# A change to a kernel

A Trainium2 kernel in raw Bass. Each change is traced through the code before it is run; then its result is given, and at the end why.

## The inputs

From the reference program:

~~~python
D_MODEL = 1024
BATCH = 1
SEQ = 512
DEPTH = 2
POOL_WIDTH = D_MODEL // 4
FOURIER_WIDTH = D_MODEL // 4
ATTN_WIDTH = D_MODEL // 2
POOL_WINDOWS = (2, 4, 8, 16)
N_POOL_GROUPS = len(POOL_WINDOWS)
POOL_GROUP_DIM = POOL_WIDTH // N_POOL_GROUPS
N_FOURIER_GROUPS = 4
FOURIER_GROUP_DIM = FOURIER_WIDTH // N_FOURIER_GROUPS
ATTN_HEADS = 4
ATTN_HEAD_DIM = ATTN_WIDTH // (2 * ATTN_HEADS)
ATTN_V_DIM = 2 * ATTN_HEAD_DIM
Q_BLOCK = 128
D_FF = 2816
IN_COLS = POOL_WIDTH + FOURIER_WIDTH + 3 * ATTN_WIDTH
NORM_EPS = 1e-6
HEAD_DIM = 64
N_HEADS_MOBA = 6
N_HEADS_DIL = 6
N_HEADS_MEM = 4
D_MOBA = N_HEADS_MOBA * HEAD_DIM
D_DIL = N_HEADS_DIL * HEAD_DIM
D_MEM = N_HEADS_MEM * HEAD_DIM
D_MIX = D_MOBA + D_DIL + D_MEM
D_IN = 4 * D_MOBA + 4 * D_DIL + 2 * D_MEM
N_MEM = 256
MOBA_BLOCK = 256
MOBA_TOPK = 3
MOBA_Q_CHUNK = 32
DIL_PATTERNS = ((128, 1), (512, 4), (2048, 16))
ROPE_THETA = 10000.0
EPS = 1e-6
_drawn_inputs = setup_inputs
def setup_inputs(seed=0):
    out = dict(first_inputs(seed))
    for name, value in second_inputs(seed + 1).items():
        if name != "x":
            out[name + "_2"] = value
    return out
def setup_inputs(seed=0):
    import zlib
    import numpy as np
    out = dict(_drawn_inputs(seed))
    spreads = {}
    factors = {'mem_2': 2.718, 'norm_g_2': 8.0, 'mem_norm_g_2': 8.0, 'qk_g_2': 8.0}
    for name, (base, spread) in spreads.items():
        noise = np.random.default_rng([zlib.crc32(name.encode()), seed]).standard_normal(out[name].shape)
        drawn = base * np.exp(spread * noise) if base else spread * noise
        out[name] = __import__('jax').numpy.asarray(drawn.astype(out[name].dtype))
    for name, factor in factors.items():
        out[name] = (out[name] * factor).astype(out[name].dtype)
    return out
~~~

## The kernel

This version passes the check below. Parts that the changes do not touch are left out, as marked.

~~~python
from contextlib import ExitStack
import math
import numpy as np
import concourse.bass as bass
from concourse import mybir
F32 = mybir.dt.float32
F32R = mybir.dt.float32r
ALU = mybir.AluOpType
ACT = mybir.ActivationFunctionType
AX_X = mybir.AxisListType.X
P = 128
D = 1024
T = 512
KB = D // P
TB = T // P
LAYERS = 2
FF = 2816
FB = FF // P
PANEL = 2048
EPS = 1e-6
MASKED = -1e30
UP_PANELS = FB
DOWN_PANELS = FB // 2
FFN_PANELS = UP_PANELS + DOWN_PANELS
MIX_PANELS = 12
OUT_PANELS = 4
LAYER1_PANELS = 2 * FFN_PANELS + MIX_PANELS + OUT_PANELS
GROUPS = 8
LAYER2_PANELS = 2 * GROUPS + OUT_PANELS
BASE2 = LAYERS * LAYER1_PANELS
ALL_PANELS = BASE2 + LAYERS * LAYER2_PANELS
SPARE_PANELS = 2
DOWN_ORDER = [4, 5, 6, 7, 0, 1, 2, 3]
DONE_ORDER = [0, 1, 4, 5, 6, 7, 2, 3]
SUM_BANK = 4
HEADS1 = 4
UNITS1 = HEADS1 * TB
SLOPES = [2.0 ** (-8.0 * (i + 1) / HEADS1) for i in range(HEADS1)]
PAD = 8
WINDOWS = (2, 4, 8, 16)
TOE = 2 * T - P
G_FFN1, G_MIX, G_FFN2, G_POOL, G_HEAD, G_KEEP, G_LAM, NV1 = 0, 8, 16, 24, 26, 30, 31, 32
G_NORM, G_MEM, G_QK, NV2 = 0, 8, 16, 32
C_ID, C_MEAN, C_HALF, C_HEAD, C_ROT = range(5)
NC = 5 * P + 1
MIX_ORDER = (
# ... lines 47 to 56 left out
MIX_UNITS = [(kind, c, i % 4, ends) for i, (kind, c, ends) in enumerate(MIX_ORDER)]
NORMED = "afqkv"
NU = len(MIX_UNITS)
NORMED_BEFORE = [sum(u[0] in NORMED for u in MIX_UNITS[:i]) for i in range(NU + 1)]
READY_BEFORE = [sum(u[3] is None for u in MIX_UNITS[:i]) for i in range(NU + 1)]
READY1 = READY_BEFORE[NU]
UNITS2 = 64
PAIR_UNITS = 2 * TB
class Stage:
    def __init__(self, l, gi, branch):
        self.l, self.gi, self.branch = l, gi, branch
        self.memory = branch is None
        if self.memory:
            self.n, self.widths = 4 * TB, [256] * (4 * TB)
            self.u0, self.heads0 = UNITS2 * l, 16 * l
        else:
            self.n, self.widths = PAIR_UNITS, [P * (b + 1) for _ in range(2) for b in range(TB)]
            self.u0 = UNITS2 * l + 4 * TB + PAIR_UNITS * (gi - 2)
            self.heads0 = 16 * l + 4 + 2 * (gi - 2)
LAG_TR = 3
LAG_OUT = 4
LAG_GATE = 5
def lagged(here, before, s, lag):
    i = s - lag
    if i < 0:
        return (before, before.n + i) if before else None
    return (here, i) if here and i < here.n else None
def run_stages(l, fori, step, producer):
    def stage(here, before, produce):
        for s in range(here.n if here else LAG_GATE + 1):
            step(here, before, s, produce)
# ... lines 88 to 142 left out
def build(nc, x, mem, stream, vecs1, vecs2, final_g, lamv, consts, dist, masks, recip, rope, out):
    ctx = ExitStack()
    with ctx:
        def sb(name, shape, dt=F32, stack=ctx):
            return stack.enter_context(nc.sbuf_tensor(name, shape, dt))
        def sem(name):
            return ctx.enter_context(nc.semaphore(name))
        x_sb = sb("x_sb", [P, KB, T])
        h_hi = sb("h_hi", [P, KB, T], F32R)
        h_lo = sb("h_lo", [P, KB, T], F32R)
        raw = sb("raw", [P, 2, PANEL])
        w_hi = sb("w_hi", [P, 2, PANEL], F32R)
        w_lo = sb("w_lo", [P, 2, PANEL], F32R)
        cst = sb("cst", [P, NC])
        v1_all = sb("v1_all", [P, LAYERS * NV1])
        v1 = sb("v1", [P, NV1])
        v2_all = sb("v2_all", [P, LAYERS * NV2])
        v2 = sb("v2", [P, NV2])
        fin_g = sb("fin_g", [P, KB])
        nlam_all = sb("nlam_all", [P, LAYERS])
        nlam = sb("nlam", [P, 1])
        sq = sb("sq", [P, 2, T])
        ms = sb("ms", [P, 2, T])
        guess = sb("guess", [P, 2, T])
        newt = sb("newt", [P, 2, T])
        hraw = sb("hraw", [P, 2, T])
# ... lines 169 to 175 left out
        def const(i):
            return cst[:, i * P:(i + 1) * P]
# ... lines 178 to 207 left out
        memn = sb("memn", [P, KB, 256], F32, two)
        qk_hi = sb("qk_hi", [P, 2, T], F32R, two)
        qk_lo = sb("qk_lo", [P, 2, T], F32R, two)
        km_hi = sb("km_hi", [P, 2, 256], F32R, two)
        km_lo = sb("km_lo", [P, 2, 256], F32R, two)
        vp_hi = sb("vp_hi", [P, TB, 2, P], F32R, two)
        vp_lo = sb("vp_lo", [P, TB, 2, P], F32R, two)
        vm_hi = sb("vm_hi", [P, 2, 2, 2, P], F32R, two)
        vm_lo = sb("vm_lo", [P, 2, 2, 2, P], F32R, two)
# ... lines 217 to 224 left out
        mh_hi = pt_hi[:].rearrange("p a (b n) -> p (a b) n", b=2)
        mh_lo = pt_lo[:].rearrange("p a (b n) -> p (a b) n", b=2)
        ps = ctx.enter_context(nc.psum_tensor("ps", [P, 8, 512], F32))
# ... lines 228 to 230 left out
        in_two = sem("in_two")
# ... lines 232 to 237 left out
        sum_step = sem("sum_step")
        guess_ready = sem("guess_ready")
        h_ready = sem("h_ready")
        h_hi_ready = sem("h_hi_ready")
        rstd_ready = sem("rstd_ready")
        rstd_turned = sem("rstd_turned")
        gate_in = sem("gate_in")
        gate_up_out = sem("gate_up_out")
        v1_ready = sem("v1_ready")
        unit_in = sem("unit_in")
        silu_ready = sem("silu_ready")
        hid_ready = sem("hid_ready")
        out_ready = sem("out_ready")
        lam_mm = sem("lam_mm")
        lam_in = sem("lam_in")
        lam_exp = sem("lam_exp")
        lam_done = sem("lam_done")
        unit_ready = sem("unit_ready")
        unit_hi = sem("unit_hi")
# ... lines 257 to 275 left out
        memh_ready = sem("memh_ready")
        chunk_ready = sem("chunk_ready")
# ... lines 278 to 288 left out
        t_scores, t_max, t_exp, t_att, t_tr, t_thi, t_tlo = (
            sem(f"t_{n}") for n in ("scores", "max", "exp", "att", "tr", "thi", "tlo"))
# ... lines 291 to 295 left out
        def slot(ap, p):
            return ap[:, p % 2, :]
        units1 = [(h, b) for h in range(HEADS1) for b in range(TB)]
        @block.sync
        def _(sp):
# ... lines 301 to 308 left out
            for i in range(KB):
                sp.wait_ge(x_ready, 8 * (3 * LAYERS + 1 + LAYERS) + DONE_ORDER.index(i) + 1)
                sp.dma_start(out[:, i, :], x_sb[:, i, :]).then_inc(stored, 16)
            sp.wait_ge(stored, 16 * KB)
        @block.gpsimd
        def _(gp):
            with gp.Fori(0, (ALL_PANELS + SPARE_PANELS) // 2) as i:
                for s in range(2):
                    gp.wait_ge(hi_split, 2 * i + s + 1)
                    gp.tensor_tensor(w_lo[:, s, :], raw[:, s, :], w_hi[:, s, :].bitcast(F32),
                                     ALU.subtract).then_inc(lo_split, 1)
        @block.tensor
        def _(pe):
            def three(dst, l_hi, l_lo, r_hi, r_lo, first, last):
                pe.matmul(dst, l_hi, r_hi, start=first, stop=False)
                pe.matmul(dst, l_hi, r_lo, start=False, stop=False)
                return pe.matmul(dst, l_lo, r_hi, start=False, stop=last)
            def sum_squares(n):
                pe.wait_ge(x_ready, 8 * n + DONE_ORDER.index(SUM_BANK) + 1)
                for i in range(KB):
                    add_square(n, i)
            def panel(p):
                pe.wait_ge(lo_split, p + 1)
            def add_square(n, i):
                pe.wait_ge(square_ready, 8 * n + i + 1)
                pe.matmul(ps[:, SUM_BANK, :], const(C_MEAN), sq[:, i % 2, :],
                          start=(i == 0), stop=(i == KB - 1)).then_inc(sum_step, 1)
# ... lines 336 to 352 left out
            def up(p, c, s):
                panel(p)
                w = [t[:, s, :].rearrange("p (k g n) -> p k g n", k=KB, g=2) for t in (w_hi, w_lo)]
                for k in range(KB):
                    for g in range(2):
                        mm = three(ps[:, 2 * (c % 2) + g, :], w[0][:, k, g, :], w[1][:, k, g, :],
                                   h_hi[:, k, :], h_lo[:, k, :], k == 0, k == KB - 1)
                mm.then_inc(panel_done, 1)
# ... lines 361 to 376 left out
            def feed_forward(n, F, p0, odd):
                first_panel(n, p0, odd)
                up(p0 + 1, 1, 1 - odd)
                with pe.Fori(1, FB // 2) as i:
                    for c in range(2):
                        pe.wait_ge(gate_up_out, FB * F + 2 * i + c - 1)
                        up(p0 + 2 * i + c, c, (odd + c) % 2)
                pd = p0 + UP_PANELS
                pe.wait_ge(hid_ready, FB * F + 2)
                down(pd, 0, odd % 2, F, first=True)
                with pe.Fori(0, (DOWN_PANELS - 3) // 2) as i:
                    for e in range(2):
                        down(pd + 1 + 2 * i + e, 1 + 2 * i + e, (odd + 1 + e) % 2, F)
                for d in (DOWN_PANELS - 2, DOWN_PANELS - 1):
                    down(pd + d, d, (odd + d) % 2, F, last=(d == DOWN_PANELS - 1))
            def project_out(p0, odd, ready):
                for j in range(OUT_PANELS):
                    panel(p0 + j)
                    w = [t[:, (odd + j) % 2, :].rearrange("p (k g n) -> p k g n", k=KB, g=2) for t in (w_hi, w_lo)]
                    for g in range(2):
                        for k in range(KB):
                            if j == 0 and g == 0:
                                ready(k)
                            mm = three(ps[:, DONE_ORDER[2 * j + g], :], w[0][:, k, g, :], w[1][:, k, g, :],
                                       h_hi[:, k, :], h_lo[:, k, :], k == 0, k == KB - 1)
                        if g == 0:
                            mm.then_inc(out_ready, 1)
                    mm.then_inc(panel_done, 1)
            def mixer1(l, n, p0):
                lo0 = NU * l
                def finish(i, mm):
                    mm.then_inc(unit_ready if MIX_UNITS[i][3] is None else panel_done, 1)
                def free_bank(i):
                    pe.wait_ge(unit_lo, lo0 + i - 3)
                def feature_major(i, j):
                    panel(p0 + j)
                    w = [t[:, (j + 1) % 2, :].rearrange("p (k g n) -> p k g n", k=KB, g=2) for t in (w_hi, w_lo)]
                    for g in range(2):
                        if i + g >= 4:
                            free_bank(i + g)
                        for k in range(KB):
                            mm = three(ps[:, MIX_UNITS[i + g][2], :], w[0][:, k, g, :], w[1][:, k, g, :],
                                       h_hi[:, k, :], h_lo[:, k, :], k == 0, k == KB - 1)
                        finish(i + g, mm)
                    return i + 2
# ... lines 422 to 485 left out
                for s in range(UNITS1 + 6):
                    if s < UNITS1:
                        h, b = units1[s]
                        if s >= 2:
                            pe.wait_ge(s_max, u0 + s - 1)
                        for j in range(2):
                            r, c = slice(64 * j, 64 * j + 64), slice(P * b, P * b + P)
# ... lines 493 to 495 left out
                    if 3 <= s <= UNITS1 + 2:
                        u = s - 3
                        pe.wait_ge(s_att, u0 + u + 1)
                        if u >= 2:
                            pe.wait_ge(s_tlo, u0 + u - 1)
                        for kb in range(TB):
                            mm = pe.transpose(ps[:, 4 + u % 2, P * kb:P * kb + P],
                                              att1[:, u % 2, P * kb:P * kb + P], const(C_ID))
                        mm.then_inc(s_tr, 1)
                    if s >= 4 and (s - 4) % TB == TB - 1 and s - 4 < UNITS1:
                        h = (s - 4) // TB
                        pe.wait_ge(s_tlo, u0 + s - 3)
                        if h:
                            pe.wait_ge(s_oguess, HEADS1 * l + h)
# ... lines 510 to 514 left out
                    if s >= 5 and (s - 5) % TB == TB - 1 and s - 5 < UNITS1:
# ... lines 516 to 519 left out
                        pe.matmul(ps[:, 7 - h % 2, :], const(C_HEAD), sq[:, 0, :],
                                  start=True, stop=True).then_inc(s_osum, 1)
                project_out(p0 + MIX_PANELS, 1,
                            lambda k: pe.wait_ge(s_y, HEADS1 * l + k - 3) if k >= 4 else None)
            def chunk_slices(s):
                return [t[:, s, :].rearrange("p (k g n) -> p k g n", k=KB, g=2) for t in (w_hi, w_lo)]
# ... lines 526 to 541 left out
            def scores(stage, u):
                h, b = u // TB, u % TB
                r, c, w = slice(64 * (h % 2), 64 * (h % 2) + 64), slice(P * b, P * b + P), slice(0, stage.widths[u])
                if stage.memory:
                    k_split = km_hi[r, h // 2, w], km_lo[r, h // 2, w]
                else:
                    k_split = qk_hi[r, 1, w], qk_lo[r, 1, w]
                return three(ps[:, u % 2, w], qk_hi[r, h // 2, c], qk_lo[r, h // 2, c], *k_split, True, True)
# ... lines 550 to 599 left out
            def producer(l, gi, beside):
                G = GROUPS * l + gi
                p = BASE2 + LAYER2_PANELS * l + 2 * gi
                rot0 = 12 * l + 2 * (gi - 2)
                def rotate(j):
                    pe.matmul(ps[:, 6, :], const(C_ROT), xs[:, j, :], start=True, stop=True)
                    pe.matmul(ps[:, 7, :], const(C_HALF), sq[:, j, :], start=True, stop=True).then_inc(hn_mm, 1)
# ... lines 607 to 631 left out
                return step
            def stack2(l):
                n = 3 * LAYERS + 1 + l
                p0 = BASE2 + LAYER2_PANELS * l
                g0 = GROUPS * l
                sum_squares(n)
                for k in range(KB):
                    pe.wait_ge(memh_ready, 8 * l + k + 1)
                mem_group(g0, p0, mh_hi, mh_lo, 256, [lambda: None] * 4)
                pe.wait_ge(v_in, 7 * l + 1)
                for c in range(2):
                    for tb in range(2):
                        mm = pe.transpose(ps[:, 4, 256 * tb + P * c:256 * tb + P * c + P],
                                          hraw[:, c, P * tb:P * tb + P], const(C_ID))
                mm.then_inc(v_tr, 1)
                mem_group(g0 + 1, p0 + 2, h_hi, h_lo, T, [
                    lambda: pe.wait_ge(hn_in, 2 * g0 + 1), lambda: pe.wait_ge(hn_in, 2 * g0 + 2),
                    lambda: pe.wait_ge(hn_ms, 2 * g0 + 2), lambda: None])
                pe.wait_ge(hn_out, g0 + 2)
                pe.wait_ge(v_tlo, 7 * l + 1)
                pe.wait_ge(g_in, 7 * l + 1)
                run_stages(l, pe.Fori, attention_step, producer)
                project_out(p0 + 2 * GROUPS, 0, lambda k: pe.wait_ge(y_ready, 8 * l + k + 1))
            pe.wait_ge(in_small, 16 * 5)
            pe.wait_ge(lam_in, 1)
            pe.matmul(ps[:, 7, 0:4], newt[0:64, 0, 0:P], hraw[0:64, 0, 0:4],
                      start=True, stop=True).then_inc(lam_mm, 1)
            with pe.Fori(0, LAYERS) as l:
                p0 = LAYER1_PANELS * l
# ... lines 661 to 672 left out
        def _(act):
            def split(p, s):
                act.wait_ge(raw_ready[s], 8 * (p - s) + 16)
                act.activation(w_hi[:, s, :], raw[:, s, :], ACT.Copy).then_inc(hi_split, 1)
            def split_after(p, s):
                act.wait_ge(panel_done, p + 1)
                split(p + 2, s)
            def guesses(src, width, done):
                w = slice(0, width)
                act.activation(guess[:, 0, w], src, ACT.Abs_reciprocal_sqrt, bias=eps)
                act.activation(ms[:, 0, w], src, ACT.Identity, bias=eps)
                act.drain()
                act.activation(newt[:, 0, w], guess[:, 0, w], ACT.Square).then_inc(done, 1)
            def pair_guesses(width):
                w = slice(0, width)
                act.activation(guess[:, :, w], ms[:, :, w], ACT.Abs_reciprocal_sqrt)
                act.drain()
                act.activation(newt[:, :, w], guess[:, :, w], ACT.Square).then_inc(hn_guess, 1)
            def norm(n):
                for i, m in enumerate(DONE_ORDER):
                    act.wait_ge(x_ready, 8 * n + i + 1)
                    if i >= 2:
                        act.wait_ge(sum_step, 8 * n + i - 1)
                    act.activation(sq[:, i % 2, :], x_sb[:, m, :], ACT.Square).then_inc(square_ready, 1)
                act.wait_ge(sum_step, 8 * n + 8)
                guesses(ps[:, SUM_BANK, :], T, guess_ready)
            def gained(n, last_panel, odd, h_free):
                gain = G_FFN1 if n[1] == 0 else G_MIX if n[1] == 1 else G_FFN2
                n = n[0]
                def square(i):
                    if i >= 2:
                        act.wait_ge(sum_step, 8 * n + i - 1)
                    act.activation(sq[:, i % 2, :], x_sb[:, DONE_ORDER[i], :], ACT.Square).then_inc(square_ready, 1)
                for i, m in enumerate(DONE_ORDER):
                    act.wait_ge(x_ready, 8 * n + i + 1)
                    if h_free and i < 2:
                        square(i)
                    if h_free and i == 2:
                        act.wait_ge(panel_done, last_panel + 1)
                    if h_free and i == 2:
                        for m2 in DONE_ORDER[:2]:
                            act.activation(h_hi[:, m2, :], x_sb[:, m2, :], ACT.Copy,
                                           scale=v1[:, gain + m2:gain + m2 + 1]).then_inc(h_hi_ready, 1)
                    if i >= 2 or not h_free:
                        act.activation(h_hi[:, m, :], x_sb[:, m, :], ACT.Copy,
                                       scale=v1[:, gain + m:gain + m + 1]).then_inc(h_hi_ready, 1)
                    if not h_free and i < 2:
                        square(i)
                if last_panel is not None:
                    split_after(last_panel, odd)
                for i in range(2, KB):
                    square(i)
                act.wait_ge(sum_step, 8 * n + KB)
                guesses(ps[:, SUM_BANK, :], T, guess_ready)
            def feed_forward(F, p0, odd):
                with act.Fori(0, FB // 2) as i:
                    for e in range(2):
                        split_after(p0 + 2 * i + e, (odd + e) % 2)
                        act.wait_ge(gate_in, FB * F + 2 * i + e + 1)
                        act.activation(hraw[:, e, :], hraw[:, e, :], ACT.Silu).then_inc(silu_ready, 1)
                pd = p0 + UP_PANELS
                with act.Fori(0, (DOWN_PANELS - 1) // 2) as i:
                    for e in range(2):
                        split_after(pd + 2 * i + e, (odd + e) % 2)
            def mixer1(l, p0):
# ... lines 738 to 770 left out
                def head_bias(h):
                    if h >= 2:
                        act.wait_ge(s_max, UNITS1 * l + TB * (h - 1))
                    act.activation(bias[:, h % 2, :], dist_sb[:], ACT.Copy, scale=-SLOPES[h]).then_inc(bias_ready, 1)
# ... lines 775 to 778 left out
                for s in range(UNITS1 + 7):
                    if s < UNITS1:
                        act.wait_ge(s_max, u0 + s + 1)
                        for j in range(2):
                            ins = act.activation(prob1[:, s % 2, j, :], prob1[:, s % 2, j, :], ACT.Exp,
# ... lines 784 to 787 left out
                    if 3 <= s <= UNITS1 + 2:
                        u = s - 3
                        h, b = units1[u]
                        act.wait_ge(s_tr, u0 + u + 1)
                        if b == 0 and h:
                            act.wait_ge(s_o, HEADS1 * l + h)
# ... lines 794 to 806 left out
            def head_norm_in(j, bank, width, gain):
                w = slice(0, width)
                if isinstance(gain, int):
                    g = v2[:, gain:gain + 1]
                else:
                    g = v2[:, bass.ds(gain, 1)]
                act.activation(xs[:, j, w], ps[:, bank, w], ACT.Copy, scale=g)
                act.activation(sq[:, j, w], ps[:, bank, w], ACT.Square).then_inc(hn_in, 1)
            def mean_square(i, j, bank, width):
                w = slice(0, width)
                act.wait_ge(hn_mm, i + 1)
                act.activation(ms[:, j, w], ps[:, bank, w], ACT.Identity, bias=eps).then_inc(hn_ms, 1)
            def attention_step(here, before, s, produce):
                if produce:
                    produce(s)
                if here:
                    w = slice(0, here.widths[s])
                    act.wait_ge(t_max, here.u0 + s + 1)
                    act.activation(prob2[:, s % 2, w], ps[:, s % 2, w] if here.memory else prob2[:, s % 2, w],
                                   ACT.Exp, bias=nmx[:, s % 2, 0:1], accum_out=ssum[:, s % 2, 0:1]).then_inc(t_exp, 1)
                unit = lagged(here, before, s, LAG_TR)
                if unit:
                    stage, u = unit
                    b, kbs = u % TB, stage.widths[u] // P
                    act.wait_ge(t_tr, stage.u0 + u + 1)
                    if b == 0 and (u or not stage.memory):
                        act.wait_ge(t_o, stage.heads0 + u // TB)
# ... lines 834 to 845 left out
            def producer(l, gi, beside):
                G = GROUPS * l + gi
# ... lines 848 to 866 left out
                def gates():
                    act.wait_ge(panel_done, p + 2)
                    if isinstance(gi, int):
                        dst = y[:, gi - 2, :]
                    else:
                        dst = y[:, bass.ds(gi - 2, 1), :]
                    act.activation(dst, ps[:, 7, :], ACT.Silu).then_inc(g_in, 1)
                    split(p + 3, 1)
                step.gates = gates
                return step
            def stack2(l):
                p0 = BASE2 + LAYER2_PANELS * l
                g0 = GROUPS * l
                norm(3 * LAYERS + 1 + l)
                act.wait_ge(chunk_ready, 2 * g0 + 1)
                head_norm_in(0, 0, 256, G_QK)
                act.wait_ge(panel_done, p0 + 1)
                head_norm_in(1, 1, 256, G_QK + 1)
                split(p0 + 2, 0)
                act.wait_ge(h_ready, 8 * (3 * LAYERS + 1 + l))
                mean_square(2 * g0, 0, 5, 256)
                mean_square(2 * g0 + 1, 1, 7, 256)
                act.drain()
                pair_guesses(256)
                act.wait_ge(chunk_ready, 2 * g0 + 2)
                act.activation(hraw[:, 0, 0:256], ps[:, 2, 0:256], ACT.Copy)
                act.wait_ge(panel_done, p0 + 2)
                act.activation(hraw[:, 1, 0:256], ps[:, 3, 0:256], ACT.Copy).then_inc(v_in, 1)
                split(p0 + 3, 1)
                act.wait_ge(v_tr, 7 * l + 1)
                for h in range(2):
                    ins = act.activation(
                        vm_hi[:, :, :, h, 64 * h:64 * h + 64],
                        ps[:, 4, :].rearrange("p (t c n) -> p t c n", t=2, c=2)[:, :, :, 64 * h:64 * h + 64], ACT.Copy)
                ins.then_inc(v_thi, 1)
                act.wait_ge(chunk_ready, 2 * g0 + 3)
                act.wait_ge(hn_out, g0 + 1)
                head_norm_in(0, 0, T, G_QK + 2)
                act.wait_ge(panel_done, p0 + 3)
                head_norm_in(1, 1, T, G_QK + 3)
                split(p0 + 4, 0)
                mean_square(2 * g0 + 2, 0, 5, T)
                mean_square(2 * g0 + 3, 1, 7, T)
                act.drain()
                pair_guesses(T)
                act.wait_ge(chunk_ready, 2 * g0 + 4)
                act.activation(y[:, 6, :], ps[:, 2, :], ACT.Silu)
                act.wait_ge(panel_done, p0 + 4)
                act.activation(y[:, 7, :], ps[:, 3, :], ACT.Silu).then_inc(g_in, 1)
                split(p0 + 5, 1)
                run_stages(l, act.Fori, attention_step, producer)
                for j in range(OUT_PANELS):
                    split_after(p0 + 2 * GROUPS + j, j % 2)
# ... lines 920 to 928 left out
                p0 = LAYER1_PANELS * l
                act.wait_ge(v1_ready, l + 1)
                gained((3 * l, 0), None, 0, False)
                feed_forward(2 * l, p0, 0)
                gained((3 * l + 1, 1), p0 + FFN_PANELS - 1, 0, False)
                mixer1(l, p0 + FFN_PANELS)
                gained((3 * l + 2, 2), p0 + LAYER1_PANELS - FFN_PANELS - 1, 0, True)
                feed_forward(2 * l + 1, p0 + LAYER1_PANELS - FFN_PANELS, 1)
                split_after(p0 + LAYER1_PANELS - 1, 1)
            norm(3 * LAYERS)
            act.dma_start(mask[:].rearrange("p a n -> p (a n)"), masks).then_inc(in_two, 16)
            act.dma_start(rope_sb[:].rearrange("p a n -> p (a n)"), rope).then_inc(in_two, 16)
            act.dma_start(memn[:].rearrange("p k n -> p (k n)"), mem).then_inc(in_two, 16)
            act.wait_ge(in_two, 48)
            for i in range(KB):
                if i >= 2:
                    act.wait_ge(mem_sum, i - 1)
                act.activation(sq[:, i % 2, 0:256], memn[:, i, :], ACT.Square).then_inc(mem_sq, 1)
            act.wait_ge(mem_sum, KB)
            act.wait_ge(x_ready, 8 * (3 * LAYERS + 2))
            guesses(ps[:, 5, 0:256], 256, mem_guess)
            act.wait_ge(mem_normed, 1)
            with act.Fori(0, LAYERS) as l:
                stack2(l)
        @block.vector
        def _(dve):
            rstd = guess[:, 0, :]
            def newton(width, slots=1):
                at = (slice(None), slice(0, slots), slice(0, width))
                dve.tensor_tensor(newt[at], ms[at], newt[at], ALU.mult)
                dve.drain()
                dve.tensor_scalar(newt[at], newt[at], -0.5, 1.5, ALU.mult, ALU.add)
                dve.drain()
                dve.tensor_tensor(guess[at], newt[at], guess[at], ALU.mult)
                dve.drain()
            def remainder(dst, src, hi):
                return dve.tensor_tensor(dst, src, hi.bitcast(F32), ALU.subtract)
            def norm(n, gain):
                dve.wait_ge(guess_ready, n + 1)
                newton(T)
                wholes = [hraw[:, 0, :], hraw[:, 1, :], newt[:, 1, :]]
                def whole(k):
                    dve.scalar_tensor_tensor(out=wholes[k % 3], in0=x_sb[:, k, :], scalar=gain[:, k:k + 1],
                                             in1=rstd, op0=ALU.mult, op1=ALU.mult)
                whole(0)
                dve.drain()
                for k in range(KB):
                    dve.tensor_copy(h_hi[:, k, :], wholes[k % 3])
                    if k + 1 < KB:
                        whole(k + 1)
                    dve.drain()
                    remainder(h_lo[:, k, :], wholes[k % 3], h_hi[:, k, :]).then_inc(h_ready, 1)
            def low(n, i, gain):
                m = DONE_ORDER[i]
                dve.wait_ge(h_hi_ready, 8 * n + i + 1)
                dve.scalar_tensor_tensor(out=h_lo[:, m, :], in0=x_sb[:, m, :], scalar=gain[:, m:m + 1],
                                         in1=h_hi[:, m, :].bitcast(F32), op0=ALU.mult,
                                         op1=ALU.subtract).then_inc(h_ready, 1)
            def update(done, scale, n=None, gain=None, lag=1):
                for i in range(KB + lag):
                    if i < KB:
                        m = DONE_ORDER[i]
                        dve.wait_ge(*done(i))
                        dve.scalar_tensor_tensor(out=x_sb[:, m, :], in0=ps[:, m, :], scalar=scale, in1=x_sb[:, m, :],
                                                 op0=ALU.mult, op1=ALU.add).then_inc(x_ready, 1)
                    if n is not None and 0 <= i - lag < KB:
                        low(n, i - lag, gain)
            def feed_forward(n, F, p0, o0, next_n, next_gain):
                dve.wait_ge(guess_ready, n + 1)
                newton(T)
                with dve.Fori(0, FB // 2) as i:
                    for e in range(2):
                        dve.wait_ge(panel_done, p0 + 2 * i + e + 1)
                        c = bass.ds(2 * i + e, 1)
                        dve.tensor_tensor(hraw[:, e, :], ps[:, 2 * e, :], rstd, ALU.mult).then_inc(gate_in, 1)
                        dve.tensor_tensor(sq[:, e, :], ps[:, 2 * e + 1, :], rstd, ALU.mult).then_inc(gate_up_out, 1)
                        dve.drain()
                        dve.wait_ge(silu_ready, FB * F + 2 * i + e + 1)
                        dve.tensor_tensor(sq[:, e, :], hraw[:, e, :], sq[:, e, :], ALU.mult)
                        dve.drain()
                        dve.tensor_copy(hid_hi[:, c, :], sq[:, e:e + 1, :])
                        dve.drain()
                        remainder(hid_lo[:, c, :], sq[:, e:e + 1, :], hid_hi[:, c, :]).then_inc(hid_ready, 1)
                update(lambda i: (panel_done, p0 + FFN_PANELS) if i == KB - 1 else (out_ready, o0 + i + 1),
                       0.5, next_n, next_gain)
            def project_out(p0, o0, next_n=None, next_gain=None):
                update(lambda i: (panel_done, p0 + i // 2 + 1) if i % 2 else (out_ready, o0 + i // 2 + 1),
                       1.0, next_n, next_gain, KB)
# ... lines 1017 to 1043 left out
            def mixer1(l, n, p0):
# ... lines 1045 to 1096 left out
                for s in range(UNITS1 + 8):
                    if s < UNITS1:
                        h, b = units1[s]
                        dve.wait_ge(s_scores, u0 + s + 1)
                        if b == 0:
                            dve.wait_ge(bias_ready, HEADS1 * l + h + 1)
                        if s >= 2:
                            dve.wait_ge(s_att, u0 + s - 1)
                        dve.memset(tick[:], 0.0)
                        for j in range(2):
# ... lines 1107 to 1109 left out
                        dve.drain()
                        dve.tensor_scalar(nmx[:, s % 2, :], mx[:, s % 2, :], -1.0, None, ALU.mult).then_inc(s_max, 1)
                    if 1 <= s <= UNITS1:
                        u = s - 1
                        dve.wait_ge(s_exp, u0 + u + 1)
                        if u >= 2:
                            dve.wait_ge(s_tr, u0 + u - 1)
                        dve.reciprocal(rsum[:, u % 2, :], ssum[:, u % 2, :])
                        dve.drain()
# ... lines 1119 to 1121 left out
                        dve.scalar_tensor_tensor(out=att1[:, u % 2, :], in0=prob1[:, u % 2, 1, :],
                                                 scalar=rsum[:, u % 2, 1:2], in1=att1[:, u % 2, :],
                                                 op0=ALU.mult, op1=ALU.add).then_inc(s_att, 1)
                    if 3 <= s <= UNITS1 + 2:
                        u = s - 3
                        q = slice(P * units1[u][1], P * units1[u][1] + P)
                        dve.wait_ge(s_thi, u0 + u + 1)
                        remainder(at_lo[:, :, q], ps[:, 4 + u % 2, :].rearrange("p (k n) -> p k n", k=TB),
                                  at_hi[:, :, q]).then_inc(s_tlo, 1)
# ... lines 1131 to 1141 left out
            def head_norm(G, width, scales):
                dve.wait_ge(hn_guess, G + 1)
                newton(width, 2)
                w = slice(0, width)
                for j in range(2):
                    dve.scalar_tensor_tensor(out=xs[:, j, w], in0=xs[:, j, w], scalar=scales[j], in1=guess[:, j, w],
                                             op0=ALU.mult, op1=ALU.mult)
                dve.drain()
            def head_split(width, dst_hi, dst_lo):
                w = slice(0, width)
                dve.tensor_copy(dst_hi[:, :, w], xs[:, :, w])
                dve.drain()
                remainder(dst_lo[:, :, w], xs[:, :, w], dst_hi[:, :, w]).then_inc(hn_out, 1)
            def attention_step(here, before, s, produce):
                if here:
                    w, b = slice(0, here.widths[s]), s % TB
                    dve.wait_ge(t_scores, here.u0 + s + 1)
                    if lagged(here, before, s, 2):
                        dve.wait_ge(t_att, here.u0 + s - 1)
                    if here.memory:
                        dve.tensor_reduce(mx[:, s % 2, 0:1], ps[:, s % 2, w], AX_X, ALU.max)
                    else:
                        dve.memset(tick[:], 0.0)
                        dve.tensor_tensor_reduce(prob2[:, s % 2, w], ps[:, s % 2, w],
                                                 mask[:, here.branch, T - P - P * b:T],
                                                 1.0, -3e38, ALU.add, ALU.max, mx[:, s % 2, 0:1])
                    dve.drain()
                    dve.tensor_scalar(nmx[:, s % 2, 0:1], mx[:, s % 2, 0:1], -1.0, None, ALU.mult).then_inc(t_max, 1)
                unit = lagged(here, before, s, 1)
                if unit:
                    stage, u = unit
                    w = slice(0, stage.widths[u])
                    dve.wait_ge(t_exp, stage.u0 + u + 1)
                    if u >= 2 or not stage.memory:
                        dve.wait_ge(t_tr, stage.u0 + u - 1)
                    dve.reciprocal(rsum[:, u % 2, 0:1], ssum[:, u % 2, 0:1])
                    dve.drain()
                    dve.tensor_scalar(att2[:, u % 2, w], prob2[:, u % 2, w], rsum[:, u % 2, 0:1], None,
                                      ALU.mult).then_inc(t_att, 1)
                unit = lagged(here, before, s, LAG_TR)
                if unit:
                    stage, u = unit
                    q, kbs = slice(P * (u % TB), P * (u % TB) + P), stage.widths[u] // P
                    dve.wait_ge(t_thi, stage.u0 + u + 1)
                    remainder(pt_lo[:, 0:kbs, q], ps[:, 2 + u % 2, 0:P * kbs].rearrange("p (k n) -> p k n", k=kbs),
                              pt_hi[:, 0:kbs, q]).then_inc(t_tlo, 1)
                unit = lagged(here, before, s, LAG_GATE)
                if unit and unit[1] % PAIR_UNITS == PAIR_UNITS - 1:
# ... lines 1190 to 1195 left out
                    else:
                        c = bass.ds(stage.gi - 2, 1)
                    dve.tensor_tensor(y[:, c, :], y[:, c, :], ps[:, 5:6, :], ALU.mult).then_inc(t_y, 1)
                if here and not here.memory and s == 5:
                    dve.wait_ge(v_thi, 7 * here.l + here.gi)
# ... lines 1201 to 1207 left out
            def producer(l, gi, beside):
                G = GROUPS * l + gi
                def step(s):
                    if s in (3, 5):
                        j = (s - 3) // 2
                        dve.wait_ge(hn_mm, 2 * G + j + 1)
                        dve.tensor_tensor(xs[:, j, :], xs[:, j, :], rope_sb[:, 0, :], ALU.mult)
                        dve.tensor_tensor(hraw[:, 1, :], ps[:, 6, :], rope_sb[:, 1, :], ALU.mult)
                        dve.drain()
                        dve.tensor_tensor(xs[:, j, :], xs[:, j, :], hraw[:, 1, :], ALU.add).then_inc(hn_rot, 1)
                    if s == 6:
                        head_norm(G, T, (0.125, 1.0))
                    if s == beside.n - 1:
                        dve.wait_ge(t_scores, beside.u0 + beside.n)
                        head_split(T, qk_hi, qk_lo)
                return step
            def stack2(l):
                n = 3 * LAYERS + 1 + l
                p0 = BASE2 + LAYER2_PANELS * l
                g0 = GROUPS * l
                dve.tensor_copy(v2[:], v2_all[:, bass.ds(NV2 * l, NV2)])
                dve.drain()
                for k in range(KB):
                    g = v2[:, G_MEM + k:G_MEM + k + 1]
                    dve.tensor_scalar(mh_hi[:, k, :], memn[:, k, :], g, None, ALU.mult)
                    dve.drain()
                    dve.scalar_tensor_tensor(out=mh_lo[:, k, :], in0=memn[:, k, :], scalar=g,
                                             in1=mh_hi[:, k, :].bitcast(F32), op0=ALU.mult,
                                             op1=ALU.subtract).then_inc(memh_ready, 1)
                norm(n, v2[:, G_NORM:G_NORM + KB])
                head_norm(g0, 256, (1.0, 1.0))
                head_split(256, km_hi, km_lo)
                dve.wait_ge(v_thi, 7 * l + 1)
                for h in range(2):
                    s = slice(64 * h, 64 * h + 64)
                    ins = remainder(vm_lo[:, :, :, h, s],
                                    ps[:, 4, :].rearrange("p (t c n) -> p t c n", t=2, c=2)[:, :, :, s],
                                    vm_hi[:, :, :, h, s])
                ins.then_inc(v_tlo, 1)
                head_norm(g0 + 1, T, (0.125, 0.125))
                head_split(T, qk_hi, qk_lo)
                run_stages(l, dve.Fori, attention_step, producer)
                dve.drain()
                dve.tensor_copy(h_hi[:, 0, :], y[:, 0, :])
                for k in range(KB):
                    dve.drain()
                    if k + 1 < KB:
                        dve.tensor_copy(h_hi[:, k + 1, :], y[:, k + 1, :])
                    remainder(h_lo[:, k, :], y[:, k, :], h_hi[:, k, :]).then_inc(y_ready, 1)
                project_out(p0 + 2 * GROUPS, 18 * LAYERS + OUT_PANELS * l)
            dve.wait_ge(in_small, 16 * 5)
            dve.memset(newt[0:64, 0, 0:P], 1.0)
            dve.drain()
            dve.tensor_tensor(hraw[0:64, 0, 0:4], hraw[0:64, 1, 0:4], hraw[0:64, 1, 4:8], ALU.mult).then_inc(lam_in, 1)
            dve.wait_ge(lam_exp, 1)
            e = hraw[:, 1, 8:12].rearrange("p (l n) -> p l n", l=LAYERS)
            dve.tensor_tensor(nlam_all[:], e[:, :, 1], e[:, :, 0], ALU.subtract)
            dve.drain()
            dve.tensor_tensor(nlam_all[:], nlam_all[:],
# ... lines 1267 to 1277 left out
                                  v1[:, G_KEEP:G_KEEP + 1], None, ALU.mult)
                dve.drain()
                dve.engine_nop().then_inc(v1_ready, 1)
                for i in range(KB):
                    low(3 * l, i, v1[:, G_FFN1:G_FFN1 + KB])
                feed_forward(3 * l, 2 * l, p0, 18 * l, 3 * l + 1, v1[:, G_MIX:G_MIX + KB])
                mixer1(l, 3 * l + 1, p0 + FFN_PANELS)
                feed_forward(3 * l + 2, 2 * l + 1, p0 + LAYER1_PANELS - FFN_PANELS,
                             18 * l + KB - 1 + OUT_PANELS, None, None)
            dve.wait_ge(guess_ready, 3 * LAYERS + 1)
            newton(T)
            for m in DONE_ORDER:
                dve.scalar_tensor_tensor(out=x_sb[:, m, :], in0=x_sb[:, m, :], scalar=fin_g[:, m:m + 1], in1=rstd,
                                         op0=ALU.mult, op1=ALU.mult).then_inc(x_ready, 1)
            for z in (vp_hi, vp_lo, vm_hi, vm_lo):
                dve.memset(z[:].bitcast(F32), 0.0)
            dve.drain()
            dve.wait_ge(mem_guess, 1)
            newton(256)
            for k in range(KB):
                ins = dve.tensor_tensor(memn[:, k, :], memn[:, k, :], guess[:, 0, 0:256], ALU.mult)
            ins.then_inc(mem_normed, 1)
            dve.drain()
            with dve.Fori(0, LAYERS) as l:
                stack2(l)
def blocks(w, cols):
    r, n = w.shape
    return w.reshape(r // P, P, n // cols, cols).transpose(2, 1, 0, 3).reshape(n // cols, P, -1)
def weight_stream(inp, const):
    out = np.zeros((ALL_PANELS + SPARE_PANELS, P, PANEL), np.float32)
    at = 0
    def put(panels):
        nonlocal at
        out[at:at + len(panels), :, :panels.shape[2]] = panels
        at += len(panels)
    def feed_forward(gate, up, down):
        both = np.stack([gate.reshape(D, FB, P), up.reshape(D, FB, P)], 2).reshape(D, 2 * FF)
        put(blocks(both, 2 * P))
        put(down.reshape(DOWN_PANELS, 2, P, D).transpose(0, 2, 1, 3).reshape(DOWN_PANELS, P, PANEL))
    def out_blocks(w):
        put(blocks(w.reshape(D, KB, P)[:, DONE_ORDER].reshape(D, D), 2 * P))
    for l in range(LAYERS):
        feed_forward(inp["ffn1_w_gate"][l], inp["ffn1_w_up"][l], inp["ffn1_w_down"][l])
        w_in = blocks(inp["w_in"][l], 2 * P)
        put(w_in[:4])
        put(const["chan"][None])
        put(w_in[4:6])
        put(const["seq"])
        put(w_in[6:])
        four = inp["fourier_w"][l].reshape(2, P, 2 * P).transpose(1, 0, 2).reshape(P, 4 * P)
        pool = np.zeros((P, 2, P), np.float32)
        for g in range(4):
            s = slice(64 * (g % 2), 64 * (g % 2) + 64)
            pool[s, g // 2, s] = inp["pool_w"][l][g]
        put(np.concatenate([four, pool.reshape(P, 2 * P)], 1)[None])
        out_blocks(inp["w_out"][l])
        feed_forward(inp["ffn2_w_gate"][l], inp["ffn2_w_up"][l], inp["ffn2_w_down"][l])
    for l in range(LAYERS):
        w = inp["w_in_2"][l]
        put(blocks(inp["w_mem_kv_2"][l], 2 * P))
        put(blocks(w[:, 3072:3584], 2 * P))
        for branch in range(2):
            for j in range(3):
                q, k, v, g = (w[:, 1536 * branch + 384 * i + P * j:][:, :P] for i in range(4))
                put(blocks(np.concatenate([q, k, v, g], 1), 2 * P))
        out_blocks(inp["w_out_2"][l])
    assert at == ALL_PANELS
    return out
def columns(v):
    return v.reshape(-1, P).T
def kernel(**inputs):
# ... lines 1349 to 1354 left out
    vecs1 = [np.concatenate([
        columns(inp["ffn1_norm"][l]), columns(inp["mix_norm"][l]), columns(inp["ffn2_norm"][l]),
        columns(inp["pool_scale"][l]), columns(inp["attn_head_norm"][l]),
        np.full((P, 1), 1.0 - start[l], f), np.full((P, 1), start[l], f)], 1) for l in range(LAYERS)]
    vecs2 = [np.concatenate([
        columns(inp["norm_g_2"][l]), columns(inp["mem_norm_g_2"][l]),
        np.concatenate([inp["qk_g_2"][l][[5, 5, 4, 4] + 3 * [0, 1] + 3 * [2, 3]].T] * 2, 0)], 1) for l in range(LAYERS)]
    lamv = np.stack([inp[n][l] for a in "qk" for l in range(LAYERS) for n in (f"lam_{a}1", f"lam_{a}2")], 1)
    feature_major = lambda a: a[0].T.reshape(KB, P, -1).transpose(1, 0, 2).reshape(P, -1)
    arrays = {
        "x": feature_major(inp["x"]), "mem": feature_major(inp["mem_2"]),
        "stream": weight_stream(inp, const),
        "vecs1": np.concatenate(vecs1, 1), "vecs2": np.concatenate(vecs2, 1),
        "final_g": columns(inp["final_norm"]), "lamv": lamv, "consts": const["consts"],
        "dist": const["dist"], "masks": const["masks"].reshape(P, 2, TOE)[:, :, :T].reshape(P, 2 * T),
        "recip": const["recip"], "rope": const["rope"],
    }
    arrays = {k: np.ascontiguousarray(v) for k, v in arrays.items()}
    nc = bacc.Bacc("TRN2", target_bir_lowering=False, num_devices=1)
    args = [nc.dram_tensor(f"in_{k}", a.shape, mybir.dt.from_np(a.dtype), kind="ExternalInput").ap()
            for k, a in arrays.items()]
    args.append(nc.dram_tensor("out_x", (P, KB, T), F32, kind="ExternalOutput").ap())
# ... lines 1377 to 1382 left out
~~~

## The check

Each version is built for the chip and then run in the instruction-level simulator with its race detector on. The run must end, and the outputs must be finite and agree with the reference within bounds. A version can fail by a data race, a semaphore race, a deadlock, NaN or inf, wrong values, a read of memory that it has not written, or a refusal by the build. The simulator fills memory that was never written with NaN and refuses most reads of bytes that still belong to an earlier tile.

## Change 1, to the kernel above

~~~diff
--- before.py
+++ after.py
@@ -156,7 +156,7 @@
         cst = sb("cst", [P, NC])
         v1_all = sb("v1_all", [P, LAYERS * NV1])
         v1 = sb("v1", [P, NV1])
-        v2_all = sb("v2_all", [P, LAYERS * NV2])
+        v2_all = sb("v2_all", [P, (LAYERS + 1) * NV2])
         v2 = sb("v2", [P, NV2])
         fin_g = sb("fin_g", [P, KB])
         nlam_all = sb("nlam_all", [P, LAYERS])
@@ -935,10 +935,10 @@
                 gained((3 * l + 2, 2), p0 + LAYER1_PANELS - FFN_PANELS - 1, 0, True)
                 feed_forward(2 * l + 1, p0 + LAYER1_PANELS - FFN_PANELS, 1)
                 split_after(p0 + LAYER1_PANELS - 1, 1)
-            norm(3 * LAYERS)
+            act.dma_start(memn[:].rearrange("p k n -> p (k n)"), mem).then_inc(in_two, 16)
             act.dma_start(mask[:].rearrange("p a n -> p (a n)"), masks).then_inc(in_two, 16)
             act.dma_start(rope_sb[:].rearrange("p a n -> p (a n)"), rope).then_inc(in_two, 16)
-            act.dma_start(memn[:].rearrange("p k n -> p (k n)"), mem).then_inc(in_two, 16)
+            norm(3 * LAYERS)
             act.wait_ge(in_two, 48)
             for i in range(KB):
                 if i >= 2:
@@ -955,11 +955,10 @@
             rstd = guess[:, 0, :]
             def newton(width, slots=1):
                 at = (slice(None), slice(0, slots), slice(0, width))
-                dve.tensor_tensor(newt[at], ms[at], newt[at], ALU.mult)
-                dve.drain()
-                dve.tensor_scalar(newt[at], newt[at], -0.5, 1.5, ALU.mult, ALU.add)
-                dve.drain()
-                dve.tensor_tensor(guess[at], newt[at], guess[at], ALU.mult)
+                dve.scalar_tensor_tensor(out=newt[at], in0=ms[at], scalar=0.5, in1=newt[at], op0=ALU.mult, op1=ALU.mult)
+                dve.drain()
+                dve.scalar_tensor_tensor(out=guess[at], in0=newt[at], scalar=1.5, in1=guess[at],
+                                         op0=ALU.subtract, op1=ALU.mult, reverse0=True)
                 dve.drain()
             def remainder(dst, src, hi):
                 return dve.tensor_tensor(dst, src, hi.bitcast(F32), ALU.subtract)
@@ -1167,6 +1166,8 @@
                                                  1.0, -3e38, ALU.add, ALU.max, mx[:, s % 2, 0:1])
                     dve.drain()
                     dve.tensor_scalar(nmx[:, s % 2, 0:1], mx[:, s % 2, 0:1], -1.0, None, ALU.mult).then_inc(t_max, 1)
+                if produce and s == here.n - 1:
+                    head_split(T, qk_hi, qk_lo)
                 unit = lagged(here, before, s, 1)
                 if unit:
                     stage, u = unit
@@ -1217,23 +1218,21 @@
                         dve.tensor_tensor(xs[:, j, :], xs[:, j, :], hraw[:, 1, :], ALU.add).then_inc(hn_rot, 1)
                     if s == 6:
                         head_norm(G, T, (0.125, 1.0))
-                    if s == beside.n - 1:
-                        dve.wait_ge(t_scores, beside.u0 + beside.n)
-                        head_split(T, qk_hi, qk_lo)
                 return step
+            def memory_norm(l):
+                for k in range(KB):
+                    g = v2_all[:, bass.ds(NV2 * l + G_MEM + k, 1)]
+                    dve.tensor_scalar(mh_hi[:, k, :], memn[:, k, :], g, None, ALU.mult)
+                    dve.drain()
+                    dve.scalar_tensor_tensor(out=mh_lo[:, k, :], in0=memn[:, k, :], scalar=g,
+                                             in1=mh_hi[:, k, :].bitcast(F32), op0=ALU.mult,
+                                             op1=ALU.subtract).then_inc(memh_ready, 1)
             def stack2(l):
                 n = 3 * LAYERS + 1 + l
                 p0 = BASE2 + LAYER2_PANELS * l
                 g0 = GROUPS * l
                 dve.tensor_copy(v2[:], v2_all[:, bass.ds(NV2 * l, NV2)])
                 dve.drain()
-                for k in range(KB):
-                    g = v2[:, G_MEM + k:G_MEM + k + 1]
-                    dve.tensor_scalar(mh_hi[:, k, :], memn[:, k, :], g, None, ALU.mult)
-                    dve.drain()
-                    dve.scalar_tensor_tensor(out=mh_lo[:, k, :], in0=memn[:, k, :], scalar=g,
-                                             in1=mh_hi[:, k, :].bitcast(F32), op0=ALU.mult,
-                                             op1=ALU.subtract).then_inc(memh_ready, 1)
                 norm(n, v2[:, G_NORM:G_NORM + KB])
                 head_norm(g0, 256, (1.0, 1.0))
                 head_split(256, km_hi, km_lo)
@@ -1254,6 +1253,7 @@
                     if k + 1 < KB:
                         dve.tensor_copy(h_hi[:, k + 1, :], y[:, k + 1, :])
                     remainder(h_lo[:, k, :], y[:, k, :], h_hi[:, k, :]).then_inc(y_ready, 1)
+                memory_norm(l + 1)
                 project_out(p0 + 2 * GROUPS, 18 * LAYERS + OUT_PANELS * l)
             dve.wait_ge(in_small, 16 * 5)
             dve.memset(newt[0:64, 0, 0:P], 1.0)
@@ -1284,13 +1284,13 @@
                 mixer1(l, 3 * l + 1, p0 + FFN_PANELS)
                 feed_forward(3 * l + 2, 2 * l + 1, p0 + LAYER1_PANELS - FFN_PANELS,
                              18 * l + KB - 1 + OUT_PANELS, None, None)
+            for z in (vp_hi, vp_lo, vm_hi, vm_lo):
+                dve.memset(z[:].bitcast(F32), 0.0)
             dve.wait_ge(guess_ready, 3 * LAYERS + 1)
             newton(T)
             for m in DONE_ORDER:
                 dve.scalar_tensor_tensor(out=x_sb[:, m, :], in0=x_sb[:, m, :], scalar=fin_g[:, m:m + 1], in1=rstd,
                                          op0=ALU.mult, op1=ALU.mult).then_inc(x_ready, 1)
-            for z in (vp_hi, vp_lo, vm_hi, vm_lo):
-                dve.memset(z[:].bitcast(F32), 0.0)
             dve.drain()
             dve.wait_ge(mem_guess, 1)
             newton(256)
@@ -1298,6 +1298,7 @@
                 ins = dve.tensor_tensor(memn[:, k, :], memn[:, k, :], guess[:, 0, 0:256], ALU.mult)
             ins.then_inc(mem_normed, 1)
             dve.drain()
+            memory_norm(0)
             with dve.Fori(0, LAYERS) as l:
                 stack2(l)
 def blocks(w, cols):
@@ -1364,7 +1365,7 @@
     arrays = {
         "x": feature_major(inp["x"]), "mem": feature_major(inp["mem_2"]),
         "stream": weight_stream(inp, const),
-        "vecs1": np.concatenate(vecs1, 1), "vecs2": np.concatenate(vecs2, 1),
+        "vecs1": np.concatenate(vecs1, 1), "vecs2": np.concatenate(vecs2 + vecs2[:1], 1),
         "final_g": columns(inp["final_norm"]), "lamv": lamv, "consts": const["consts"],
         "dist": const["dist"], "masks": const["masks"].reshape(P, 2, TOE)[:, :, :T].reshape(P, 2 * T),
         "recip": const["recip"], "rope": const["rope"],
~~~

### Trace

1. The hunks in order.
 - `v2_all` grows from 64 to 96 columns, 128 bytes more per partition.
 - On ACT, the loads of `memn`, `mask` and `rope_sb` (semaphore `in_two`) move ahead of `norm(3 * LAYERS)`.
 - `newton` becomes two `scalar_tensor_tensor` instructions on `newt`, `ms` and `guess`, one with `reverse0=True`.
 - On DVE, `head_split(T, qk_hi, qk_lo)` moves from the producer's `step` into `attention_step`, without its own `t_scores` wait.
 - The loop writing `mh_hi`/`mh_lo` (aliases of `pt_hi`/`pt_lo`) becomes `memory_norm`, with gains read from `v2_all` and increments on `memh_ready`.
 - `memory_norm(l + 1)` is called before `project_out` in `stack2`.
 - The memsets of `vp_*` and `vm_*` move before the `guess_ready` wait.
 - `memory_norm(0)` is called before the second loop.
 - On the host, `vecs2` gets a third copy of 32 columns.

2. The `v2_all` growth. The trips of `memory_norm` are l = 0, 1, 2. The last reads columns 64 + 8 + k, so 72 to 79, inside 96. The host array is `np.concatenate(vecs2 + vecs2[:1], 1)`, 96 columns wide. The load of `v2_all` is in left-out lines; the DVE stream waits `in_small` at 80 before anything else. The third slot is finite data, and its result is never used. Closed as far as the printed lines go.

3. The early loads. Question: could phase-one tensors under `memn`, `mask` or `rope_sb` still be in use? ACT's last instruction group in the loop is `split_after(p0 + LAYER1_PANELS - 1, 1)`, which waits `panel_done` at the count of the last down panel. The PE has then finished reading `hid_hi` and `hid_lo`, and `hid_ready` ordered DVE's writes of them before that. DVE's last `update` touches `ps` and `x_sb`, which belong to `ctx`. `norm(3 * LAYERS)` uses `sq`, `ms`, `guess` and `newt`, also in `ctx`. The consumer still waits for `in_two` at 48, the full total of three loads. It closes on the `panel_done` wait.

4. The moved memsets. DVE's last `update` waits `(panel_done, p0 + FFN_PANELS)` at i = 7, so DVE also knows that the PE is past the hidden tiles. The four tensors are not touched by ACT's three loads. The `dve.drain()` after the `x_ready` loop still follows the memsets. Closed.

5. `newton`. The first instruction gives newt = (ms · 0.5) · newt. After the drain, the reversed subtract gives 1.5 − newt, and the product with `guess` is the old value. All operands are SBUF, start at partition 0, and share the same two free dimensions. Both drains needed for the read-after-write remain. Whether the builder accepts `reverse0` on this instruction is not shown; the arithmetic it names is right.

6. The moved `head_split`. For a memory stage n = 16 and for a pair stage n = 8. At s = n − 1, the same step has already waited `t_scores` at `here.u0 + s + 1`, that is `here.u0 + here.n`. This is the old wait, provided `beside` is `here`; that line of `run_stages` is left out. `xs` was finished at s = 6 by `head_norm`, which ends in a drain, and the split comes one step or more later. It now increments `hn_out` before DVE's `t_exp` wait for unit n − 2. Question: does the PE lean on `hn_out` for freeing bank 0 of the next stage? Unit n − 1 in bank 1 was never covered by that order, so the PE needs a wait of its own there; its lines are left out. No fault is shown.

7. `memory_norm(l + 1)` writes `pt_hi` and `pt_lo`. Question: may the PE still read them for the last head? Before it, DVE has gone through `run_stages`, whose last gate multiply reads `ps[:, 5:6, :]`, the output of the last attention product; the wait in front of it is in left-out lines. ACT's `pt_hi` writes are met by DVE's `t_thi` waits. `memn` is a separate tensor, still intact. Increments of `memh_ready` run 8, 16, 24; PE waits 1–8 and then 9–16. These counts agree. The register-offset gain `v2_all[:, bass.ds(...)]` resembles the scale ACT takes from `v2[:, bass.ds(gain, 1)]`, though on DVE no printed line has such a scalar.

8. What the removed loop also ordered. Formerly DVE ran `dve.tensor_copy(v2[:], v2_all[...])`, a drain, then the eight `memh_ready` increments. The PE waited for those before `mem_group`, which leads to `chunk_ready`, and ACT waits `chunk_ready` at `2 * g0 + 1` before `head_norm_in(0, 0, 256, G_QK)`. That call reads `g = v2[:, gain:gain + 1]`, column 16 of `v2`. So the old chain placed DVE's copy before ACT's read.

9. The new chain at l = 0. DVE runs `memory_norm(0)`, raising `memh_ready` to 8, and only then enters `stack2(0)` and copies `v2`. The next DVE increment after the copy is `h_ready` in `norm`, which itself waits `guess_ready`. Question: does ACT meet any other DVE increment issued after the copy before it reads `v2`?
 - ACT's `norm(7)` waits `x_ready` at 57 to 64, raised by the scaling loop before the copy, and `sum_step` from the PE.
 - The PE's `sum_squares(7)` waits `x_ready` and `square_ready`; its `memh_ready` waits 1 to 8 are met before the copy.
 - The first `mem_group` call is passed four `lambda: None` waits, and panels come through `lo_split` from GPSIMD.
 - ACT's `act.wait_ge(h_ready, 8 * (3 * LAYERS + 1 + l))` stands after both `head_norm_in` calls.
 The body of `mem_group` is left out, but nothing printed there orders the copy.

10. The same at l = 1. `memory_norm(1)` raises `memh_ready` to 16 inside `stack2(0)`, then `project_out` raises `x_ready`, and only afterwards does `stack2(1)` overwrite `v2`. ACT's `norm(8)` and `chunk_ready` at 17 again rest on the earlier increments, while ACT reads `v2` columns 16 and 17. The copy of layer 1 and that read have no order. DVE's drain orders nothing for ACT: the Trainium skill's overview says that the engines are parallel and synchronize only through semaphores.

11. Does timing hide it? The copy is 32 columns, and the PE must do a whole memory panel before `chunk_ready`, so the bytes read would likely be right. That is no ordering, and the race detector judges ordering. Wrong values or NaN are therefore less likely than a report of the race on `v2`.

12. Weighing. The early loads, the memsets and the `newton` rewrite show no fault on printed lines; `reverse0` and the register-offset scalar leave a small doubt about the build. The fault met first when run is the unordered write of `v2` by DVE and its read by ACT, already in layer 0, because `memh_ready` no longer follows the copy. Only a wait hidden in `mem_group` could save it. The forecast is a data race.

Verdict before the run: it fails with a data race (chance of passing: 8 in 100).

### Result

The version failed with a data race.

~~~text
RaceCondition: Single-core race (core 0)
READ(v2) without proper synchronization with prior op WRITE(v2) which is DVE instruction #1141, but this READ is only synchronized with DVE instructions through #1140.
Prior Instruction I-7048 : DVE TensorCopy out=[dt.float32@v2_set:[[32, 128], [1, 32]]] in=[dt.float32@v2_all_set:R[DVE_tmp_7053][[96, 128], [1, 32]]] 
Current Instruction I-5269 : ACT Activation wait:S[chunk_ready]>=R[Activation_tmp_5266] out=[dt.float32@xs_set:[[1024, 128], [1, 256]]] in=[dt.float32@ps_set:[[4096, 128], [1, 256]], 0, dt.float32@v2_set+16:[[32, 128], [1, 1]], 0] func=ActivationFunctionType.Copy 
~~~

## Trying a fix

Steps 8 to 10 found this fault. I-5269, waiting `chunk_ready`, reads `v2_set+16` with DVE covered through #1140; the `v2` copy is #1141. The repair copies `v2` before the `memh_ready` increments, keeping the early memory work and the relocated loop.

~~~diff
--- before.py
+++ after.py
@@ -1221,4 +1221,5 @@
                 return step
             def memory_norm(l):
+                dve.tensor_copy(v2[:], v2_all[:, bass.ds(NV2 * l, NV2)])
                 for k in range(KB):
                     g = v2_all[:, bass.ds(NV2 * l + G_MEM + k, 1)]
@@ -1232,5 +1233,4 @@
                 p0 = BASE2 + LAYER2_PANELS * l
                 g0 = GROUPS * l
-                dve.tensor_copy(v2[:], v2_all[:, bass.ds(NV2 * l, NV2)])
                 dve.drain()
                 norm(n, v2[:, G_NORM:G_NORM + KB])
~~~

The copy now precedes every `memh_ready` increment, with a drain between, so the chain through `chunk_ready` orders ACT's reads. The new risk is overwriting `v2` early: DVE has by then waited `hn_guess` for every group, behind ACT's last gain read, and the third copy ends at column 96. `stack2` keeps its drain. What remains are `pt_hi` reuse and the moved `head_split`, whose PE waits are left out; a pass is likelier than not. Chance of passing: 77 in 100.

The patched version passed the check.

The pass confirms that the copy ahead of `memh_ready` orders ACT's read; the patched version was not run on a chip. The patch cures the fault and gives up no printed part of the change, but trip l = 2 now copies 32 columns of `v2` that no printed line reads. The forecast's "for every group" rests partly on left-out ACT lines. Moving ACT's `h_ready` wait above the first `head_norm_in` would be another place. No hunk was tested alone.

## Why change 1 failed

The deciding rule comes from the Trainium skill's overview: engines synchronize only through semaphores. Before the change, the position of the copy ahead of the eight `memh_ready` increments protected ACT's read, through the PE. On a chip nothing orders the pair in the failing version either. Timing would likely put the short copy first, but that is not run, so actual harm is unclear.

The trace in hindsight. Steps 8, 9 and 10 decided it, and they hold. Steps 6, 7 and 9 rested partly on left-out lines of `run_stages`, `attention_step` and `mem_group`. The message settles that `mem_group` hides no wait that orders the copy. The patched version keeps `reverse0=True`, the register-offset scalar, the moved `head_split` and the early loads, so those doubts close for the check. Step 11 goes too far in saying that the PE must do a whole memory panel before `chunk_ready`: ACT reads bank 0 after `chunk_ready` and waits for `panel_done` at `p0 + 1` only before bank 1, so `chunk_ready` likely marks the panel's first half. Its remark on timing remains not run.

To carry over. When a block that raises a semaphore is moved ahead of another read or write on the same engine, check which accesses on other engines had relied on that increment to cover it, here ACT's read of `v2` after DVE's copy.
